# A change to a kernel

A Trainium2 kernel in Tile for eight cores. Each change is traced through the code before it is run; then its result is given, and at the end why.

## The inputs

From the reference program:

~~~python
D_MODEL = 1024
BATCH = 1
SEQ = 256
DEPTH = 2
N_MIXERS = 2
N_POOL_LAYERS = (DEPTH + 1) // 2
N_DN_LAYERS = DEPTH // 2
RMS_EPS = 1e-6
POOL_WINDOWS = (2, 4, 8, 16)
POOL_GROUPS = len(POOL_WINDOWS)
POOL_GROUP_DIM = D_MODEL // POOL_GROUPS
DN_HEAD_DIM = 128
DN_HEADS = D_MODEL // DN_HEAD_DIM
DN_KEY_DIM = DN_HEADS * DN_HEAD_DIM
DN_CONV = 4
DN_CHUNK = 64
DN_IN_DIM = 4 * DN_KEY_DIM + 2 * DN_HEADS
DENSE_FF = 2816
N_EXPERTS = 8
TOP_K = 2
EXPERT_FF = 3584
kernel_name = "hybrid_pool_gdn_moe_trunk"
_drawn_inputs = setup_float32
def setup_float32(seed: int = 0) -> dict:
    key = jax.random.key(0)
    ks = jax.random.split(key, 24)
    f32 = jnp.float32
    D = D_MODEL
    NP, ND = N_POOL_LAYERS, N_DN_LAYERS
    def nrm(k, shape, fan_in):
        return jax.random.normal(k, shape, f32) * (fan_in ** -0.5)
    def gain(k, shape):
        return 1.0 + 0.05 * jax.random.normal(k, shape, f32)
    dt = jnp.exp(jax.random.uniform(ks[10], (ND, DN_HEADS), f32,
                                    minval=math.log(1e-3), maxval=math.log(1e-1)))
    return {
        "x": jax.random.normal(ks[0], (BATCH, SEQ, D), f32),
        "norm_mix_g": gain(ks[1], (DEPTH, D)),
        "norm_ffn_g": gain(ks[2], (DEPTH, D)),
        "pool_w_in": nrm(ks[3], (NP, D, D), D),
        "pool_w_group": nrm(ks[4], (NP, POOL_GROUPS, POOL_GROUP_DIM, POOL_GROUP_DIM), POOL_GROUP_DIM),
        "pool_scale": gain(ks[5], (NP, D)),
        "dn_w_in": nrm(ks[6], (ND, D, DN_IN_DIM), D),
        "dn_conv_w": nrm(ks[7], (ND, DN_CONV, 3 * DN_KEY_DIM), DN_CONV),
        "dn_a_log": jnp.log(jax.random.uniform(ks[8], (ND, DN_HEADS), f32, minval=1.0, maxval=16.0)),
        "dn_dt_bias": dt + jnp.log(-jnp.expm1(-dt)),
        "dn_norm_g": gain(ks[9], (ND, DN_HEAD_DIM)),
        "dn_w_out": nrm(ks[11], (ND, DN_KEY_DIM, D), DN_KEY_DIM),
        "ffn_w_gate": nrm(ks[12], (NP, D, DENSE_FF), D),
        "ffn_w_up": nrm(ks[13], (NP, D, DENSE_FF), D),
        "ffn_w_down": nrm(ks[14], (NP, DENSE_FF, D), DENSE_FF),
        "moe_router_w": nrm(ks[15], (ND, D, N_EXPERTS), D),
        "moe_router_b": 0.01 * jax.random.normal(ks[16], (ND, N_EXPERTS), f32),
        "moe_w_gate": nrm(ks[17], (ND, N_EXPERTS, D, EXPERT_FF), D),
        "moe_w_up": nrm(ks[18], (ND, N_EXPERTS, D, EXPERT_FF), D),
        "moe_w_down": nrm(ks[19], (ND, N_EXPERTS, EXPERT_FF, D), EXPERT_FF),
        "final_norm_g": gain(ks[20], (D,)),
    }
def setup_float32(seed=0):
    import zlib
    import numpy as np
    out = dict(_drawn_inputs(seed))
    spreads = {}
    factors = {'moe_router_b': 2.815}
    for name, (base, spread) in spreads.items():
        noise = np.random.default_rng([zlib.crc32(name.encode()), seed]).standard_normal(out[name].shape)
        drawn = base * np.exp(spread * noise) if base else spread * noise
        out[name] = __import__('jax').numpy.asarray(drawn.astype(out[name].dtype))
    for name, factor in factors.items():
        out[name] = (out[name] * factor).astype(out[name].dtype)
    return out
def setup_inputs():
    return {k: jnp.asarray(v).astype(jnp.bfloat16) for k, v in setup_float32(0).items()}
~~~

## The kernel

This version passes the check below. Parts that the changes do not touch are left out, as marked.

~~~python
import numpy as np
import ml_dtypes
import concourse.bass as bass
from concourse import mybir
ALL = ("core_a", "core_b", "hbm")
F32 = mybir.dt.float32
BF = mybir.dt.bfloat16
I32 = mybir.dt.int32
OP = mybir.AluOpType
AF = mybir.ActivationFunctionType
GROUPS = [list(range(8))]
EPS = 1e-6
CAP = 96
def input_shard_spec():
# ... lines 15 to 24 left out
        "moe_w_gate": (None, ALL, None, None),
        "moe_w_up": (None, ALL, None, None),
        "moe_w_down": (None, ALL, None, None),
# ... lines 28 to 66 stand in the diff
        w = (2, 4, 8, 16)[c // 2]
        for o in range(256):
            lo = max(0, o - w + 1)
            band[c, lo : o + 1, o] += 1.0 / min(o + 1, w)
        band[c, t, t] -= 1.0
# ... lines 72 to 96 stand in the diff
            mybir.DependencyInfo(kind, mybir.DependencyReason.DATA),
            reason=why,
        )
    since, tabled = [], [None]
    def act(*a, **kw):
        d = S.activation(*a, **kw)
        if tabled[0] is not None:
            link(d, tabled[0], mybir.DependencyClass.NoSync, "table")
        since.append(d)
        return d
    def table(name):
        p = S.preload_act_table_set(name)
        for d in since:
            link(p, d, mybir.DependencyClass.NoSync, "table")
        if tabled[0] is not None:
            link(p, tabled[0], mybir.DependencyClass.NoSync, "table")
# ... lines 113 to 115 left out
    def wload(out_, in_, dep=None):
        d = nc.sync.dma_start(out=out_, in_=in_)
        if dep is not None:
            link(d, dep, mybir.DependencyClass.Sync, "pace")
        if last_w[0] is not None:
            link(d, last_w[0], mybir.DependencyClass.NoSync, "order")
# ... lines 122 to 128 stand in the diff
    hT = [persist.tile([128, 8, 256], BF, name="hT%d" % i, tag="hT", bufs=2) for i in range(2)]
    hown = persist.tile([128, 256], F32, name="hown")
    ones_1 = persist.tile([128, 128], BF, name="ones_1")
    ones8 = persist.tile([8, 128], F32, name="ones8")
    epsc = persist.tile([128, 1], F32, name="epsc")
    rc = persist.tile([128, 2], F32, name="rc")
    rows = []
    rw = persist.tile([128, 8, 9], BF, name="rw")
# ... lines 137 to 145 stand in the diff
    dn = tc.alloc_tile_pool(name="dn", bufs=1, side="right")
    rb = dn.tile([128, 256], F32, name="rb")
# ... lines 148 to 154 stand in the diff
        for _ in range(2 * n):
            d = T.matmul(p_[:, 0:w], ones_1[:], ones_1[:, 0:w], start=True, stop=True)
            if dep is not None:
                link(d, dep, mybir.DependencyClass.NoSync, "warm")
            dep = d
        return dep
    V.memset(ones_1[:], 1.0)
    warm(18, None)
    xs = early.tile([128, 2, 1024], BF, name="xs", tag="xs")
    grow = early.tile([32, 128], BF, name="grow")
    crow = early.tile([12, 128], BF, name="crow")
    xo = early.tile([128, 2, 128], BF, name="xo")
    pw = early.tile([128, 8, 256], BF, name="pw")
    band = early.tile([128, 2, 256], BF, name="band")
    pg = early.tile([128, 2, 128], BF, name="pg")
# ... lines 170 to 193 stand in the diff
    mix_g0 = gains[:, 0:8]
    gown = persist.tile([128, 3], F32, name="gown")
    for i, row in enumerate((16, 8, 24)):
        V.tensor_copy(gown[:, i : i + 1], gains[:, bass.ds(pid + row, 1)])
# ... lines 198 to 201 left out
    act(junks[:, 0, :], xs[:, 0, :], AF.Square, accum_out=ss0[:, 0:1])
    for k in range(8):
        ps = ptile([128, 256], BF)
        for tt in range(2):
            T.transpose(ps[:, tt * 128 : tt * 128 + 128], xs[:, tt, k * 128 : k * 128 + 128], ident[:])
# ... lines 207 to 214 left out
    for tt in range(2):
        ps = ptile([128, 256])
# ... lines 217 to 220 left out
    for j in range(2):
        ps = ptile([128, 256])
        for tt in range(2):
            T.matmul(ps[:], u[:, tt, j * 128 : j * 128 + 128], band[:, tt, :], start=tt == 0, stop=tt == 1)
        if j:
            act(mT[:, j, :], ps[:], AF.Copy)
# ... lines 227 to 232 stand in the diff
    act(xoT[:], ps[:], AF.Copy)
    scf = early.tile([128, 1], F32, name="scf")
    V.tensor_copy(scf[:], scol[:])
    ps = ptile([128, 256])
    for j in range(2):
        T.matmul(ps[:], pg[:, j, :], mT[:, j, :], start=j == 0, stop=j == 1)
    V.scalar_tensor_tensor(hown[:], ps[:], scf[:], xoT[:], OP.mult, OP.add)
    def share(i, dst, nwarm=0):
        rows.append(persist.tile([8, 256], F32, name="rows%d" % i, tag="rows", bufs=2))
        rown = persist.tile([1, 256], F32, name="rown%d" % i, tag="rown")
        hsend = persist.tile([128, 256], BF, name="hsend%d" % i, tag="hsend")
        V.tensor_scalar(hsend[:], hown[:], gown[:, i : i + 1], None, OP.mult)
        act(sqo[:], hown[:], AF.Square)
        p_ = ptile([1, 256])
        mm = T.matmul(p_[:], ones_1[:, 0:1], sqo[:], start=True, stop=True)
        if nwarm:
            warm(nwarm, mm)
        mark = act(rown[:], p_[:], AF.Copy)
        with tc.collective(replica_groups=GROUPS, shared_outs=[dst, rows[i][:]], sems=2) as cc:
            a = cc.remote_dma_broadcast_einops(dst, hsend[:], remote_sem=cc.sems[0], repeat="R p f -> S p R f")
            b = cc.remote_dma_broadcast_einops(rows[i][:], rown[:], remote_sem=cc.sems[1], repeat="R p f -> S (R p) f")
# ... lines 254 to 256 left out
    def rms_row(i):
        p_ = ptile([128, 256])
        T.matmul(p_[:], ones8[:], rows[i][:], start=True, stop=True)
        act(lrow[:], p_[:], AF.Ln, scale=1.0 / 1024, bias=epsc[:])
        act(rb[:], lrow[:], AF.Exp, scale=-0.5)
    def rms_col(i, lc):
        p_ = ptile([128, 2])
        for tt in range(2):
            T.matmul(p_[:, tt : tt + 1], rows[i][:, tt * 128 : tt * 128 + 128], ones8[:, 0:1], start=True, stop=True)
        act(lc[:], p_[:], AF.Ln, scale=1.0 / 1024, bias=epsc[:])
        act(rc[:], lc[:], AF.Exp, scale=-0.5)
    mark = share(0, hT[0][:], 12)
# ... lines 269 to 286 left out
    with tc.collective(replica_groups=GROUPS, shared_outs=[facts[:]], sems=3) as cc:
        incs = []
        for m in range(3):
            n = min(128, 352 - 128 * m)
            ps = ptile([128, 2, 256])
            for i, w in enumerate((fgate, fup)):
                for k in range(8):
                    mm = T.matmul(ps[0:n, i, :], w[:, k, m:256:2] if m < 2 else w[:, k, 256:352], hT[0][:, k, :], start=k == 0, stop=k == 7)
# ... lines 295 to 299 left out
            mark = V.tensor_tensor(fact[0:n, m, :], sg[0:n], gu[0:n, 1, :], OP.mult)
            incs.append(
                cc.remote_dma_broadcast_einops(
                    facts[0:n, m], fact[0:n, m, :], remote_sem=cc.sems[m], repeat="R p f -> S p R f"
# ... lines 304 to 316 left out
    ps = ptile([128, 256])
# ... lines 318 to 322 left out
    mark = share(1, hT[1][:], 16)
    early.release()
    latel = tc.alloc_tile_pool(name="latel", bufs=1, side="left", reuse_waits="tile")
    gate_w.append(latel.tile([128, 8, 896], BF, name="gw3"))
    up_w.append(latel.tile([128, 8, 896], BF, name="uw3"))
# ... lines 328 to 342 left out
    def pump(n, dep):
        for _ in range(min(n, len(pending))):
            o_, i_ = pending.pop(0)
            wload(o_, i_, dep)
            dep = None
    def idle(d):
        link(d, mark, mybir.DependencyClass.NoSync, "idle")
        return d
# ... lines 351 to 357 stand in the diff
    dtb2 = dn.tile([128, 2], F32, name="dtb2")
    G.memset(dtb2[:], 0.0)
    idle(V.tensor_copy(dtb2[:, 0:1], dtb[:]))
    cwf = dn.tile([128, 12], F32, name="cwf")
    ps = ptile([128, 12], BF)
# ... lines 363 to 372 stand in the diff
    G.memset(onesp[:, 0], 1.0)
# ... lines 374 to 383 stand in the diff
    h2 = hT[1]
    def flat(t):
        return t[:].rearrange("p a b -> p (a b)")
    def project(s):
        p_ = ptile([128, 256])
# ... lines 389 to 517 stand in the diff
        T.matmul(px[:, tt, :], ident[:], ident[:], start=True, stop=False)
        T.matmul(px[:, tt, :], ident[:], N1[:, tt, :], start=False, stop=False)
        T.matmul(px[:, tt, :], ident[:], N2[:, tt, :], start=False, stop=False)
        T.matmul(px[:, tt, :], B1[:, tt, :], N2[:, tt, :], start=False, stop=True)
    B4, N4, X1 = dtile("B4"), dtile("N4"), dtile("X1")
# ... lines 523 to 535 stand in the diff
        T.matmul(px[:, tt, :], ident[:], X1[:, tt, :], start=True, stop=False)
        T.matmul(px[:, tt, :], B4[:, tt, :], X1[:, tt, :], start=False, stop=True)
# ... lines 538 to 559 stand in the diff
    py = ptile([128, 384])
# ... lines 561 to 668 stand in the diff
            T.matmul(ps[:, tt, :], dwout[:, k, :], oTs[:, tt, k, :], start=k == 0, stop=k == 7)
    V.tensor_tensor(hown[:], flat(ps), hown[:], OP.add)
    hT.append(persist.tile([128, 8, 256], BF, name="hT2", tag="hT", bufs=2))
    mark = share(2, hT[2][:], 16)
    dn.release()
    later = tc.alloc_tile_pool(name="later", bufs=1, side="right", reuse_waits="tile")
    down_w.append(later.tile([128, 2, 28, 256], BF, name="dw1"))
    idsel = later.tile([128, 1024], BF, name="idsel")
# ... lines 677 to 683 stand in the diff
            ins["final_norm_g"].rearrange("(o c) -> o c", o=4)[q : q + 1, :].broadcast_to([32, 256]),
        )
    pending += down_chunks(2) + down_chunks(3)
# ... lines 687 to 689 left out
    acts = later.tile([128, 28, CAP], BF, name="acts", tag="acts")
    extra = persist.tile([128, 2, 1024], BF, name="extra", tag="hT", bufs=2)
    rl = later.tile([128, 2], F32, name="rl")
    rms_col(2, rl)
    psl = ptile([128, 2, 9])
    for tt in range(2):
# ... lines 696 to 698 left out
    for tt in range(2):
        ps = ptile([128, 1024], BF)
        for k in range(8):
            mm = T.transpose(ps[:, k * 128 : k * 128 + 128], h3[:, k, tt * 128 : tt * 128 + 128], ident[:])
# ... lines 703 to 707 left out
    sel = later.tile([128, 2], F32, name="sel")
    selb = later.tile([128, 2], BF, name="selb")
    for tt in range(2):
        V.scalar_tensor_tensor(L[:, tt, :], psl[:, tt, :], rc[:, tt : tt + 1], rbf[:], OP.mult, OP.add)
    for tt in range(2):
        V.scalar_tensor_tensor(eqm[:, tt, :], L[:, tt, 0:8], L[:, tt, 8:9], mlow[:], OP.is_equal, OP.mult)
        V.scalar_tensor_tensor(eqm[:, tt, :], L[:, tt, 0:8], L[:, tt, 8:9], eqm[:, tt, :], OP.is_gt, OP.add)
    V.tensor_reduce(rank[:], eqm[:], mybir.AxisListType.X, OP.add)
# ... lines 716 to 722 stand in the diff
    V.tensor_copy(pos[:], pspos[:])
    Pm = later.tile([128, 2, CAP], BF, name="Pm")
    Pgm = later.tile([128, 2, CAP], BF, name="Pgm")
    PgT = later.tile([CAP, 256], BF, name="PgT")
    X = later.tile([128, 8, CAP], BF, name="X", tag="X")
    partA = persist.tile([128, 2, 768], BF, name="partA", tag="hT", bufs=2)
    partB = later.tile([128, 2, 256], BF, name="partB")
    gt = later.tile([128, 2], F32, name="gt")
    pos2 = later.tile([128, 2], F32, name="pos2")
# ... lines 732 to 738 stand in the diff
            for k in range(4):
                for tt in range(2):
                    kk = 4 * half + k
                    g_ = T.matmul(px[:, k, :], hn[:, tt, kk * 128 : kk * 128 + 128], Pm[:, tt, :], start=tt == 0, stop=tt == 1)
            if half:
                act(X[:, 4:8, :], px[:], AF.Copy)
            else:
                V.tensor_copy(X[:, 0:4, :], px[:])
        return g_
    def gated():
        for tt in range(2):
            V.tensor_scalar(Pgm[:, tt, :], Pm[:, tt, :], gt[:, tt : tt + 1], None, OP.mult)
        pt = ptile([CAP, 256], BF)
        for tt in range(2):
            T.transpose(pt[:, tt * 128 : tt * 128 + 128], Pgm[:, tt, :], ident[:])
        V.tensor_copy(PgT[:], pt[:])
    def gate_up(lo=0, hi=28):
# ... lines 756 to 783 left out
        for tt in range(2):
# ... lines 785 to 802 left out
    for tt in range(2):
# ... lines 804 to 814 left out
    parts = [partA[:, :, 0:256], partA[:, :, 256:512], partA[:, :, 512:768], partB[:]]
# ... lines 816 to 828 left out
    with cmp.Else():
        gate_up()
        down_all(parts, False, True)
    table("natural_log_exp_and_others")
    recvA = later.tile([128, 2, 768], BF, name="recvA", tag="hn")
    recvB = later.tile([128, 2, 256], BF, name="recvB", tag="X")
    with tc.collective(replica_groups=GROUPS, shared_outs=[recvA[:], recvB[:]], sems=2) as cc:
        pat = "R (S p) t f -> S (R p) t f"
        ia = cc.remote_dma_broadcast_einops(recvA[:], partA[:], remote_sem=cc.sems[0], rearrange=pat)
        ib = cc.remote_dma_broadcast_einops(recvB[:], partB[:], remote_sem=cc.sems[1], rearrange=pat)
        cc.wait_inc(cc.sems[0], ia, acquire=[recvA[:]])
        cc.wait_inc(cc.sems[1], ib, acquire=[recvB[:]])
    pf = ptile([128, 256])
# ... lines 842 to 853 stand in the diff
    act(fr[:], psr[:], AF.Ln, scale=1.0 / 1024, bias=epsc[:])
    act(fr[:], fr[:], AF.Exp, scale=-0.5)
    fin = later.tile([128, 256], BF, name="fin")
    V.scalar_tensor_tensor(fin[:], pf[:], fr[:], fg[:], OP.mult, OP.mult)
    fall = later.tile([128, 8, 256], BF, name="fall", tag="acts")
    with tc.collective(replica_groups=GROUPS, shared_outs=[fall[:]], sems=1) as cc:
        inc = cc.remote_dma_broadcast_einops(fall[:], fin[:], remote_sem=cc.sems[0], repeat="R p f -> S p R f")
# ... lines 861 to 870 left out
~~~

## The check

Each version is built for the chip and then run in the instruction-level simulator with its race detector on. The run must end, and the outputs must be finite and agree with the reference within bounds. A version can fail by a data race, a semaphore race, a deadlock, NaN or inf, wrong values, a read of memory that it has not written, or a refusal by the build. The simulator fills memory that was never written with NaN and refuses most reads of bytes that still belong to an earlier tile. Tile gives a tile its slot at its first write; tiles of one tag take their slots in the order in which the code first writes them, while other ready work may be reordered; a deadlock over slots is found when the kernel is built. The race detector takes semaphore waits and drains, with what follows from them, as order. Queue order serves between TensorE's matmuls and transposes, except in the row-tile case below; on another engine it does not order a compute instruction's write after an earlier compute instruction's read, whatever the distance. It also counts as data races, when nothing orders them, two engines on one PSUM bank and 32-partition quadrant, reads included; two matmuls from different row tiles of one tiling mode into one bank and quadrant; and two Pool instructions in which different Q7 cores both read or both write the same 16 partitions, the cores being counted from each operand's start partition. A wait on an engine's compute instruction covers its earlier compute instructions. Most reads of SBUF or PSUM bytes last written under another tensor's name are refused, padding included.

## Change 1, to the kernel above

~~~diff
--- before.py
+++ after.py
@@ -28,39 +28,6 @@
     }
 def _tables():
     bf = ml_dtypes.bfloat16
-    i = np.arange(128)
-    I, J = i[:, None], i[None, :]
-    cols = {}
-    parts = []
-    at = 0
-    def add(name, a):
-        nonlocal at
-        a = np.asarray(a, np.float32)
-        assert a.shape[0] == 128
-        cols[name] = (at, at + a.shape[1])
-        at += a.shape[1]
-        parts.append(a)
-    def twice(a):
-        return np.concatenate([a, a], 1)
-    bd = I // 16 == J // 16
-    add("uincl", (I <= J))
-    add("nlow", twice(np.where(I > J, 0.0, -1e30)))
-    add("nup", twice(np.where(I < J, 0.0, -1e30)))
-    add("nupi", twice(np.where(I <= J, 0.0, -1e30)))
-    add("bd", bd)
-    for s in (16, 32, 64):
-        off = (I // (2 * s) == J // (2 * s)) & (I // s != J // s)
-        add("off%d" % s, off)
-    split = at
-    add("ustrict", (I < J))
-    add("iota", np.broadcast_to(J, (128, 128)))
-    for tt in range(2):
-        m = np.zeros((128, 32))
-        for r in range(128):
-            m[r, 2 * (r % 16) + tt] = 1
-        add("sel%d" % tt, m)
-    add("pair", I % 32 == J % 32)
-    const = np.concatenate(parts, 1).astype(bf)
     t = np.arange(256)
     band = np.zeros((8, 256, 256), np.float32)
     for c in range(8):
@@ -72,25 +39,35 @@
     mlow = np.zeros((8, 8), np.float32)
     for c in range(8):
         mlow[c, :c] = 1
-    wide = np.zeros((128, 1920), np.float32)
-    wide[i, 896 + i] = 1
-    return const, cols, band.astype(bf), mlow, wide.astype(bf), split
+    return band.astype(bf), mlow
 def kernel(tc, ins, outs):
     nc = tc.nc
-    V, S, T, G = nc.vector, nc.scalar, nc.tensor, nc.gpsimd
-    const_np, cols, band_np, mlow_np, wide_np, split = _tables()
-    const_d = nc.inline_tensor(const_np, name="k_const")
-    ident_d = nc.inline_tensor(np.eye(128).astype(ml_dtypes.bfloat16), name="k_ident")
+    band_np, mlow_np = _tables()
     band_d = nc.inline_tensor(band_np, name="k_band")
     mlow_d = nc.inline_tensor(mlow_np, name="k_mlow")
-    wide_d = nc.inline_tensor(wide_np, name="k_wide")
     pid = nc.partition_id()
     x, out = ins["x"], outs[0]
     persist = tc.alloc_tile_pool(name="persist", bufs=1)
     psum = tc.alloc_tile_pool(name="psum", bufs=1, space=bass.MemoryType.PSUM)
-    def ptile(shape, dt=F32, tag="ps", bufs=8):
+    def ptile(shape, dt=F32, tag="ps", bufs=7):
         return psum.tile(shape, dt, tag=tag, bufs=bufs, name="ps")
     last_w = [None]
+    class Pinned:
+        def __init__(self, eng):
+            self.eng, self.held, self.last = eng, False, None
+        def hold(self, on):
+            self.held, self.last = on, None
+        def __getattr__(self, name):
+            f = getattr(self.eng, name)
+            def call(*a, **kw):
+                d = f(*a, **kw)
+                if self.held:
+                    if self.last is not None:
+                        link(d, self.last, mybir.DependencyClass.NoSync, "order")
+                    self.last = d
+                return d
+            return call
+    V, S, T, G = (Pinned(e) for e in (nc.vector, nc.scalar, nc.tensor, nc.gpsimd))
     def link(d, dep, kind, why):
         tc.add_manual_dep(
             d.ins, dep.ins.name,
@@ -122,7 +99,6 @@
         last_w[0] = d
         return d
     ident = persist.tile([128, 128], BF, name="ident")
-    ctab = persist.tile([128, const_np.shape[1] - split], BF, name="ctab")
     gains = persist.tile([128, 32], F32, name="gains")
     gate_w = [persist.tile([128, 8, 896], BF, name="gw%d" % i) for i in range(3)]
     up_w = [persist.tile([128, 8, 896], BF, name="uw%d" % i) for i in range(3)]
@@ -137,9 +113,18 @@
     rbf = persist.tile([128, 9], F32, name="rbf")
     rbias = persist.tile([128, 8], BF, name="rbias")
     mlow = persist.tile([128, 8], F32, name="mlow")
-    def C(name):
-        a, b = cols[name]
-        return ctab[:, a - split : b - split] if a >= split else dtab[:, a:b]
+    def keep(t_, base, mult, pattern, fill, op=OP.is_ge):
+        G.affine_select(out=t_, in_=t_, compare_op=op, fill=fill, base=base, pattern=pattern, channel_multiplier=mult)
+    def upper(t_, strict, fill):
+        keep(t_, -strict, -1, [[1, 128]], fill)
+    def lower(t_, strict, fill):
+        keep(t_, -strict, 1, [[-1, 128]], fill)
+    def blocks(t_, n, fill):
+        keep(t_, 0, 1, [[-n, 128 // n], [0, n]], fill)
+        keep(t_, n - 1, -1, [[n, 128 // n], [0, n]], fill)
+    G.memset(ident[:], 1.0)
+    upper(ident[:], 0, 0.0)
+    lower(ident[:], 0, 0.0)
     G.memset(epsc[:], EPS)
     G.memset(ones8[:], 1.0)
     early = tc.alloc_tile_pool(name="early", bufs=1, side="left")
@@ -148,7 +133,6 @@
     lrow = dn.tile([128, 256], F32, name="lrow")
     lcol = dn.tile([128, 2], F32, name="lcol")
     sqo = dn.tile([128, 256], BF, name="sqo")
-    dtab = dn.tile([128, split], BF, name="dtab")
     table("natural_log_exp_and_others")
     def warm(n, dep, w=128):
         p_ = ptile([128, 128])
@@ -170,24 +154,49 @@
     scol = early.tile([128, 1], BF, name="scol")
     alog = dn.tile([128, 1], BF, name="alog")
     dtb = dn.tile([128, 1], BF, name="dtb")
-    ng = dn.tile([128, 128], BF, name="ng")
+    ng = dn.tile([128, 1], BF, name="ng")
     fgate = early.tile([128, 8, 352], BF, name="fgate")
     fup = early.tile([128, 8, 352], BF, name="fup")
     dwin = dn.tile([128, 8, 528], BF, name="dwin")
     dwout = dn.tile([128, 8, 128], BF, name="dwout")
     nc.sync.dma_start(out=xs[:, 0, :], in_=x[0, 0:128, :])
-    nc.scalar.dma_start(out=ident[:], in_=ident_d[:, :])
     nc.scalar.dma_start(out=xs[:, 1, :], in_=x[0, 128:256, :])
     nc.sync.dma_start(out=grow[0:16, :], in_=ins["norm_mix_g"].rearrange("l (k p) -> (l k) p", p=128))
     nc.sync.dma_start(out=grow[16:32, :], in_=ins["norm_ffn_g"].rearrange("l (k p) -> (l k) p", p=128))
     wload(pw[:], ins["pool_w_in"][0].rearrange("(k p) c -> p k c", p=128))
     wload(band[:], band_d[bass.ds(pid, 1)].rearrange("o (k p) t -> p (o k) t", p=128))
-    wload(xo[:], x[0].rearrange("(a p) d -> p a d", p=128)[:, :, bass.ds(pid * 128, 128)])
     wload(pg[:], ins["pool_w_group"][0, 0].rearrange("(k p) c -> p k c", p=128))
     wload(scol[:], ins["pool_scale"].rearrange("o c -> c o"))
-    wload(dtab[:], const_d[:, 0:split])
     wload(fgate[:], ins["ffn_w_gate"][0].rearrange("(k p) c -> p k c", p=128))
     wload(fup[:], ins["ffn_w_up"][0].rearrange("(k p) c -> p k c", p=128))
+    def mask(name, value, pool=dn):
+        t_ = pool.tile([128, 128], BF, name=name)
+        G.memset(t_[:], value)
+        return t_
+    NEG = -1e30
+    uincl = mask("uincl", 1.0)
+    upper(uincl[:], 0, 0.0)
+    nlow = mask("nlow", 0.0)
+    lower(nlow[:], 1, NEG)
+    nupb = mask("nupb", 0.0)
+    upper(nupb[:], 1, NEG)
+    blocks(nupb[:], 16, NEG)
+    nupi = mask("nupi", 0.0)
+    upper(nupi[:], 0, NEG)
+    bds = [mask("bd%d" % n, 1.0) for n in (16, 32, 64, 128)]
+    for t_, n in zip(bds, (16, 32, 64)):
+        blocks(t_[:], n, 0.0)
+    offs = [dn.tile([128, 128], BF, name="off%d" % n) for n in (16, 32, 64)]
+    for i in range(3):
+        G.tensor_tensor(offs[i][:], bds[i + 1][:], bds[i][:], OP.subtract)
+    ustrict = mask("ustrict", 1.0, persist)
+    upper(ustrict[:], 1, 0.0)
+    iota = persist.tile([128, 128], BF, name="iota")
+    m16 = persist.tile([128, 16], F32, name="m16")
+    m32 = persist.tile([128, 32], F32, name="m32")
+    sels = [persist.tile([128, 32], BF, name="sel%d" % i) for i in range(2)]
+    for t_ in sels:
+        G.memset(t_[:], 0.0)
     ps = ptile([128, 32], BF)
     T.transpose(ps[:], grow[:], ident[0:32, 0:32])
     V.tensor_copy(gains[:], ps[:])
@@ -227,6 +236,7 @@
         else:
             V.tensor_copy(mT[:, j, :], ps[:])
     xoT = early.tile([128, 256], F32, name="xoT")
+    V.tensor_copy(xo[:], xs[:, :, bass.ds(pid * 128, 128)])
     ps = ptile([128, 256], BF)
     for tt in range(2):
         T.transpose(ps[:, tt * 128 : tt * 128 + 128], xo[:, tt, :], ident[:])
@@ -351,7 +361,6 @@
     dwab = dn.tile([128, 8, 2], BF, name="dwab")
     idle(V.tensor_copy(dwab[:, :, 0], dwin[:, :, bass.ds(pid + 520, 1)].rearrange("p a o -> p (a o)")))
     idle(V.tensor_scalar(dwab[:, :, 1], dwin[:, :, bass.ds(pid + 512, 1)].rearrange("p a o -> p (a o)"), -1.0, None, OP.mult))
-    idle(V.tensor_copy(dwin[:, :, 512:514], dwab[:]))
     expa = dn.tile([128, 2], F32, name="expa")
     idle(act(expa[:, 0:1], alog[:], AF.Exp))
     idle(V.tensor_scalar(expa[:, 1:2], expa[:, 0:1], -1.0, None, OP.mult))
@@ -363,10 +372,10 @@
     T.transpose(ps[:], crow[:], ident[0:12, 0:12])
     idle(V.tensor_copy(cwf[:], ps[:]))
     dg = dn.tile([128, 12, 128], BF, name="dg")
-    for i in (1, 4, 7, 10, 0, 3, 6, 9, 2, 5, 8, 11):
+    for i in (1, 4, 7, 10):
         idle(V.tensor_scalar(dg[:, i, :], ident[:], cwf[:, i : i + 1], None, OP.mult))
     uneg = dn.tile([128, 128], F32, name="uneg")
-    idle(V.tensor_scalar(uneg[:], C("uincl"), expa[:, 1:2], None, OP.mult))
+    idle(V.tensor_scalar(uneg[:], uincl[:], expa[:, 1:2], None, OP.mult))
     aneg = dn.tile([128, 128], F32, name="aneg")
     idle(V.tensor_copy(aneg[:], expa[:, 1:2].broadcast_to([128, 128])))
     onesp = dn.tile([128, 2, 128], F32, name="onesp")
@@ -374,10 +383,16 @@
     G.memset(onesp[:, 1], -1.0)
     spad = dn.tile([128, 3, 260], BF, name="spad")
     G.memset(spad[:], 0.0)
-    wload(ng[:], ins["dn_norm_g"].broadcast_to([128, 128]), mark)
+    epsq = dn.tile([128, 128], BF, name="epsq")
+    G.memset(epsq[:], 128 * 128 * EPS)
+    epso = dn.tile([128, 1], F32, name="epso")
+    G.memset(epso[:], 128 * EPS * EPS)
+    ngf = dn.tile([128, 1], F32, name="ngf")
+    for i in (2, 5, 8, 11, 0, 3, 6, 9):
+        idle(G.tensor_scalar(dg[:, i, :], ident[:], cwf[:, i : i + 1], None, OP.mult))
+    wload(ng[:], ins["dn_norm_g"].rearrange("o c -> c o"), mark)
     wload(dwout[:], ins["dn_w_out"][0].rearrange("(k p) c -> p k c", p=128))
     wload(rw[:, :, 0:8], ins["moe_router_w"][0].rearrange("(k p) c -> p k c", p=128))
-    wload(ctab[:], const_d[:, split:])
     wload(rbias[:], ins["moe_router_b"].broadcast_to([128, 8]))
     wload(mlow[:], mlow_d[bass.ds(pid, 1), :].broadcast_to([128, 8]))
     pump(15, None)
@@ -389,129 +404,143 @@
         for k in range(8):
             T.matmul(p_[:], dwin[:, k, s * 128 : s * 128 + 128], h2[:, k, :], start=k == 0, stop=k == 7)
         return p_
-    rms_row(1)
-    pk = project(1)
-    rms_col(1, lcol)
-    psz = ptile([128, 2, 130])
-    for tt in range(2):
-        for k in range(8):
-            T.matmul(psz[:, tt, :], h2[:, k, tt * 128 : tt * 128 + 128], dwin[:, k, 384:514], start=k == 0, stop=k == 7)
-    V.tensor_tensor(spad[:, 1, 4:260], pk[:], rb[:], OP.mult)
-    xab = dn.tile([128, 2, 2], F32, name="xab")
-    for tt in range(2):
-        V.scalar_tensor_tensor(xab[:, tt, :], psz[:, tt, 128:130], rc[:, tt : tt + 1], dtb2[:], OP.mult, OP.add)
-    nab = dn.tile([128, 2, 2], F32, name="nab")
-    nabi = V.scalar_tensor_tensor(nab[:], xab[:], -1.0, xab[:], OP.mult, OP.min)
-    act(nab[:], nab[:], AF.Exp)
-    act(nab[:], nab[:], AF.Ln, bias=1.0)
-    sp = dn.tile([128, 2, 2], F32, name="sp")
-    V.scalar_tensor_tensor(sp[:], xab[:], 0.0, nab[:], OP.max, OP.add)
-    act3 = dn.tile([128, 3, 256], BF, name="act3")
+    def filler(n, w=128):
+        for _ in range(n):
+            T.matmul(wps[:, 0:w], ones_1[:], ones_1[:, 0:w], start=True, stop=True)
+    def both(m):
+        return m.unsqueeze(1).broadcast_to([128, 2, 128])
+    def coeff(ones, rhs, m_):
+        p_ = ptile([128, 2, 128])
+        T.matmul(flat(p_), ones, flat(rhs), start=True, stop=False)
+        for tt in range(2):
+            T.matmul(p_[:, tt, :], ident[:], m_, start=False, stop=tt == 1)
+        return p_
+    def expo(name, p_, bias):
+        e_ = dn.tile([128, 2, 128], BF, name=name)
+        for tt in range(2):
+            act(e_[:, tt, :], p_[:, tt, :], AF.Exp, bias=bias[:, tt : tt + 1])
+        return e_
     def conv(s):
         p_ = ptile([128, 256])
         for j in range(4):
             T.matmul(p_[:], dg[:, j * 3 + s, :], spad[:, s, 1 + j : 257 + j], start=j == 0, stop=j == 3)
         return p_
-    def sigm(src, shape, e=None):
-        if e is None:
-            e = dn.tile([128, 256], F32, name="sge", tag="sge", bufs=3)
-        e_ = e[:].rearrange("p (a b) -> p a b", a=2) if len(shape) == 3 else e[:]
-        act(e_, src, AF.Exp, scale=-1.0)
-        act(e[:], e[:], AF.Ln, bias=1.0)
-        act(e[:], e[:], AF.Exp, scale=-1.0)
-        return e
-    pck = conv(1)
-    e = sigm(pck[:], [128, 256])
-    V.tensor_tensor(act3[:, 1, :], e[:], pck[:], OP.mult)
-    pq_ = project(0)
-    pv = project(2)
-    d = V.tensor_tensor(spad[:, 2, 4:260], pv[:], rb[:], OP.mult)
-    link(d, nabi, mybir.DependencyClass.NoSync, "order")
-    pcv = conv(2)
-    d = V.tensor_tensor(spad[:, 0, 4:260], pq_[:], rb[:], OP.mult)
-    link(d, nabi, mybir.DependencyClass.NoSync, "order")
-    pcq = conv(0)
-    sqk = dn.tile([128, 2, 256], BF, name="sqk")
-    V.tensor_tensor(sqk[:, 1, :], act3[:, 1, :], act3[:, 1, :], OP.mult)
-    nsb = dn.tile([128, 2], F32, name="nsb")
-    V.tensor_scalar(nsb[:], sp[:, :, 1], -1.0, None, OP.mult)
-    a1 = dn.tile([128, 2, 128], F32, name="a1")
-    a2 = dn.tile([128, 2, 128], F32, name="a2")
-    for tt in range(2):
-        V.tensor_scalar(a1[:, tt, :], uneg[:], sp[:, tt, 0:1], None, OP.mult)
-    for tt in range(2):
-        V.scalar_tensor_tensor(a2[:, tt, :], ident[:], nsb[:, tt : tt + 1], a1[:, tt, :], OP.mult, OP.add)
-    pgc = ptile([128, 4])
-    T.matmul(pgc[:, 0:2], uneg[:], sp[:, :, 0], start=True, stop=True)
-    T.matmul(pgc[:, 2:3], aneg[:], sp[:, 0, 0:1], start=True, stop=True)
-    gcs = dn.tile([128, 3], F32, name="gcs")
-    V.tensor_copy(gcs[:], pgc[:, 0:3])
-    ngc = dn.tile([128, 2], F32, name="ngc")
-    V.tensor_scalar(ngc[:], pgc[:, 0:2], -1.0, None, OP.mult)
-    alc = dn.tile([128, 2], F32, name="alc")
-    V.tensor_tensor(alc[:], gcs[:, 0:2], nsb[:], OP.add)
-    def both(m):
-        return m.unsqueeze(1).broadcast_to([128, 2, 128])
-    def coeff(name, ones, rhs, mask, bias):
-        p_ = ptile([128, 2, 128])
-        T.matmul(flat(p_), ones, flat(rhs), start=True, stop=False)
-        T.matmul(flat(p_), ident[:], C(mask), start=False, stop=True)
-        e_ = dn.tile([128, 2, 128], BF, name=name)
-        for tt in range(2):
-            act(e_[:, tt, :], p_[:, tt, :], AF.Exp, bias=bias[:, tt : tt + 1])
-        return e_
-    pkn = ptile([128, 256])
-    T.matmul(pkn[:], ones_1[:], sqk[:, 1, :], start=True, stop=True)
-    krow = dn.tile([128, 256], F32, name="krow", tag="sge", bufs=3)
-    act(krow[:], pkn[:], AF.Ln, bias=epsc[:])
-    act(krow[:], krow[:], AF.Exp, scale=-0.5)
-    kn = dn.tile([128, 256], BF, name="kn")
-    V.tensor_tensor(kn[:], act3[:, 1, :], krow[:], OP.mult)
-    E = coeff("E", onesp[:, 1], a1, "nlow", alc)
-    ET = coeff("ET", onesp[:, 0], a2, "nup", ngc)
-    zr = dn.tile([128, 2, 128], F32, name="zr")
-    V.tensor_tensor(zr[:], psz[:, :, 0:128], rc[:].unsqueeze(2).broadcast_to([128, 2, 128]), OP.mult)
-    Eb = dn.tile([128, 2, 128], BF, name="Eb")
-    ETb = dn.tile([128, 2, 128], BF, name="ETb")
-    V.tensor_tensor(Eb[:], E[:], both(C("bd")), OP.mult)
-    V.tensor_tensor(ETb[:], ET[:], both(C("bd")), OP.mult)
-    psg = ptile([128, 2, 128])
-    for tt in range(2):
-        c = slice(tt * 128, tt * 128 + 128)
-        T.matmul(psg[:, tt, :], kn[:, c], kn[:, c], start=True, stop=True)
-    def dtile(name, bufs=1, w=128):
-        return dn.tile([128, 2, w], BF, name=name, tag=name, bufs=bufs)
+    def sg_tile():
+        return dn.tile([128, 256], F32, name="sge", tag="sge", bufs=3)
+    def sg1(e_, src):
+        act(e_[:], src, AF.Exp, scale=-1.0)
+    def sg2(e_):
+        act(e_[:], e_[:], AF.Ln, bias=1.0)
+    def sg3(e_):
+        act(e_[:], e_[:], AF.Exp, scale=-1.0)
+    def dtile(name, w=128):
+        return dn.tile([128, 2, w], BF, name=name)
     def evac(eng, dst, src, scale=1.0):
         if eng is S:
             act(dst, src, AF.Copy, scale=scale)
         else:
             V.tensor_copy(dst, src)
-    B1, N1 = dtile("B1"), dtile("N1")
+    act3 = dn.tile([128, 3, 256], BF, name="act3")
+    xab = dn.tile([128, 2, 2], F32, name="xab")
+    nab = dn.tile([128, 2, 2], F32, name="nab")
+    sp = dn.tile([128, 2, 2], F32, name="sp")
+    nsb = dn.tile([128, 2], F32, name="nsb")
+    a1 = dn.tile([128, 2, 128], F32, name="a1")
+    a2 = dn.tile([128, 2, 128], F32, name="a2")
+    gcs = dn.tile([128, 3], F32, name="gcs")
+    ngc = dn.tile([128, 2], F32, name="ngc")
+    alc = dn.tile([128, 2], F32, name="alc")
+    sqk = dn.tile([128, 256], BF, name="sqk")
+    sqq = dn.tile([128, 256], BF, name="sqq")
+    krow = dn.tile([128, 256], F32, name="krow")
+    kn = dn.tile([128, 256], BF, name="kn")
+    beta = dn.tile([128, 2], F32, name="beta")
+    kds = dn.tile([128, 1], F32, name="kds")
+    bg1 = dn.tile([128, 1], F32, name="bg1")
+    kdec = dn.tile([128, 128], BF, name="kdec")
+    bb = dn.tile([128, 384], BF, name="bb")
+    wps = psum.tile([128, 128], F32, tag="wps", bufs=1, name="wps")
+    for e_ in (V, S, T):
+        e_.hold(True)
+    rms_row(1)
+    pk = project(1)
+    V.tensor_tensor(spad[:, 1, 4:260], pk[:], rb[:], OP.mult)
+    rms_col(1, lcol)
+    pab = ptile([128, 2, 2])
+    for tt in range(2):
+        for k in range(8):
+            T.matmul(pab[:, tt, :], h2[:, k, tt * 128 : tt * 128 + 128], dwab[:, k, :], start=k == 0, stop=k == 7)
+    for tt in range(2):
+        V.scalar_tensor_tensor(xab[:, tt, :], pab[:, tt, :], rc[:, tt : tt + 1], dtb2[:], OP.mult, OP.add)
+    V.scalar_tensor_tensor(nab[:], xab[:], -1.0, xab[:], OP.mult, OP.min)
+    act(nab[:], nab[:], AF.Exp)
+    act(nab[:], nab[:], AF.Ln, bias=1.0)
+    V.scalar_tensor_tensor(sp[:], xab[:], 0.0, nab[:], OP.max, OP.add)
+    pck = conv(1)
+    ek = sg_tile()
+    sg1(ek, pck[:])
+    V.tensor_scalar(nsb[:], sp[:, :, 1], -1.0, None, OP.mult)
+    for tt in range(2):
+        V.tensor_scalar(a1[:, tt, :], uneg[:], sp[:, tt, 0:1], None, OP.mult)
+    sg2(ek)
+    sg3(ek)
+    pv = project(2)
+    pgc = ptile([128, 4])
+    T.matmul(pgc[:, 0:2], uneg[:], sp[:, :, 0], start=True, stop=True)
+    T.matmul(pgc[:, 2:3], aneg[:], sp[:, 0, 0:1], start=True, stop=True)
+    V.tensor_copy(gcs[:], pgc[:, 0:3])
+    V.tensor_scalar(ngc[:], pgc[:, 0:2], -1.0, None, OP.mult)
+    V.tensor_tensor(alc[:], gcs[:, 0:2], nsb[:], OP.add)
+    pe_ = coeff(onesp[:, 1], a1, nlow[:])
+    V.tensor_tensor(act3[:, 1, :], ek[:], pck[:], OP.mult)
+    V.tensor_tensor(sqk[:], act3[:, 1, :], act3[:, 1, :], OP.mult)
+    pkn = ptile([128, 256])
+    T.matmul(pkn[:], ones_1[:], sqk[:], start=True, stop=True)
+    for tt in range(2):
+        V.scalar_tensor_tensor(a2[:, tt, :], ident[:], nsb[:, tt : tt + 1], a1[:, tt, :], OP.mult, OP.add)
+    act(krow[:], pkn[:], AF.Ln, bias=epsc[:])
+    act(krow[:], krow[:], AF.Exp, scale=-0.5)
+    pet = coeff(onesp[:, 0], a2, nupb[:])
+    E = expo("E", pe_, alc)
+    V.tensor_tensor(spad[:, 2, 4:260], pv[:], rb[:], OP.mult)
+    V.tensor_tensor(kn[:], act3[:, 1, :], krow[:], OP.mult)
+    pcv = conv(2)
+    psg = ptile([128, 2, 128])
+    for tt in range(2):
+        c = slice(tt * 128, tt * 128 + 128)
+        T.matmul(psg[:, tt, :], kn[:, c], kn[:, c], start=True, stop=True)
+    ETb = expo("ETb", pet, ngc)
+    ev = sg_tile()
+    sg1(ev, pcv[:])
+    Eb = dtile("Eb")
+    V.tensor_tensor(Eb[:], E[:], both(bds[0][:]), OP.mult)
+    B1, N1, M = dtile("B1"), dtile("N1"), dtile("M")
     V.scalar_tensor_tensor(B1[:], psg[:], -1.0, Eb[:], OP.mult, OP.mult)
     V.scalar_tensor_tensor(N1[:], psg[:], -1.0, ETb[:], OP.mult, OP.mult)
-    M = dtile("M")
     V.scalar_tensor_tensor(M[:], psg[:], -1.0, E[:], OP.mult, OP.mult)
+    C3 = [dtile("C%d" % n) for n in (16, 32, 64)]
+    for t_, o_ in zip(C3, offs):
+        G.tensor_tensor(t_[:], M[:], both(o_[:]), OP.mult)
     def square(Bx, Nx, both=True):
         pa = ptile([128, 2, 128])
         pb = ptile([128, 2, 128]) if both else None
         for tt in range(2):
             T.matmul(pa[:, tt, :], Nx[:, tt, :], Bx[:, tt, :], start=True, stop=True)
-            if both:
+        if both:
+            for tt in range(2):
                 T.matmul(pb[:, tt, :], Bx[:, tt, :], Nx[:, tt, :], start=True, stop=True)
         return pa, pb
-    ev = sigm(pcv[:], [128, 256])
     pa, pb = square(B1, N1)
     B2, N2 = dtile("B2"), dtile("N2")
     evac(S, B2[:], pa[:])
     evac(V, N2[:], pb[:])
-    eq_ = sigm(pcq[:], [128, 256])
-    V.tensor_tensor(act3[:, 2, :], ev[:], pcv[:], OP.mult)
-    beta = dn.tile([128, 2], F32, name="beta")
-    act(beta[:], nsb[:], AF.Exp)
-    kds = dn.tile([128, 1], F32, name="kds")
-    act(kds[:], ngc[:, 0:1], AF.Exp, bias=gcs[:, 2:3])
-    bg1 = dn.tile([128, 1], F32, name="bg1")
-    act(bg1[:], alc[:, 1:2], AF.Exp)
+    sg2(ev)
+    sg3(ev)
+    pq_ = ptile([128, 256])
+    def qpart(lo, hi):
+        for k in range(lo, hi):
+            T.matmul(pq_[:], dwin[:, k, 0:128], h2[:, k, :], start=k == 0, stop=k == 7)
+    qpart(0, 4)
     pa, pb = square(B2, N2)
     px = ptile([128, 2, 128])
     for tt in range(2):
@@ -523,13 +552,11 @@
     evac(S, B4[:], pa[:])
     evac(V, N4[:], pb[:])
     evac(V, X1[:], px[:])
-    ptk = ptile([128, 4, 128], BF)
-    for tt in range(2):
-        T.transpose(ptk[:, tt, :], kn[:, tt * 128 : tt * 128 + 128], ident[:])
-    for tt in range(2):
-        T.transpose(ptk[:, 2 + tt, :], act3[:, 2, tt * 128 : tt * 128 + 128], ident[:])
-    kdec = dn.tile([128, 128], BF, name="kdec")
-    bb = dn.tile([128, 384], BF, name="bb")
+    V.tensor_tensor(act3[:, 2, :], ev[:], pcv[:], OP.mult)
+    act(beta[:], nsb[:], AF.Exp)
+    act(kds[:], ngc[:, 0:1], AF.Exp, bias=gcs[:, 2:3])
+    act(bg1[:], alc[:, 1:2], AF.Exp)
+    qpart(4, 8)
     pa, _ = square(B4, N4, False)
     px = ptile([128, 2, 128])
     for tt in range(2):
@@ -538,22 +565,23 @@
     B8, X2 = dtile("B8"), dtile("X2")
     evac(S, B8[:], pa[:])
     evac(V, X2[:], px[:])
-    V.tensor_scalar(kdec[:], ptk[:, 0, :], kds[:], None, OP.mult)
+    V.tensor_tensor(spad[:, 0, 4:260], pq_[:], rb[:], OP.mult)
+    ptk = ptile([128, 4, 128], BF)
+    for tt in range(2):
+        T.transpose(ptk[:, tt, :], kn[:, tt * 128 : tt * 128 + 128], ident[:])
+    for tt in range(2):
+        T.transpose(ptk[:, 2 + tt, :], act3[:, 2, tt * 128 : tt * 128 + 128], ident[:])
     act(bb[:, 256:384], ptk[:, 1, :], AF.Copy, scale=bg1[:])
-    for tt in range(2):
-        act(bb[:, tt * 128 : tt * 128 + 128], ptk[:, 2 + tt, :], AF.Copy, scale=beta[:, tt : tt + 1])
-    C3 = [dtile("C%d" % s) for s in (16, 32, 64)]
-    for t_, s in zip(C3, (16, 32, 64)):
-        G.tensor_tensor(t_[:], M[:], both(C("off%d" % s)), OP.mult)
-    zg = dn.tile([128, 2, 128], F32, name="zg")
-    sigm(zr[:].rearrange("p a b -> p (a b)"), [128, 256], zg[:].rearrange("p a b -> p (a b)"))
     px = ptile([128, 2, 128])
     for tt in range(2):
         T.matmul(px[:, tt, :], ident[:], X2[:, tt, :], start=True, stop=False)
         T.matmul(px[:, tt, :], B8[:, tt, :], X2[:, tt, :], start=False, stop=True)
     P16 = dtile("P16")
-    evac(V, P16[:, 0], px[:, 0])
-    evac(S, P16[:, 1], px[:, 1])
+    evac(V, P16[:], px[:])
+    for tt in range(2):
+        act(bb[:, tt * 128 : tt * 128 + 128], ptk[:, 2 + tt, :], AF.Copy, scale=beta[:, tt : tt + 1])
+    V.tensor_scalar(kdec[:], ptk[:, 0, :], kds[:], None, OP.mult)
+    pcq = conv(0)
     def rhs(y, tt):
         return y[:, 0:128] if tt == 0 else y[:, 128:384]
     pe, ps32, ps64 = (ptile([128, 2, 128]) for _ in range(3))
@@ -561,108 +589,130 @@
     for tt in range(2):
         T.matmul(pe[:, tt, :], ident[:], ident[:], start=True, stop=False)
         T.matmul(pe[:, tt, :], C3[0][:, tt, :], P16[:, tt, :], start=False, stop=True)
+    for tt in range(2):
         T.matmul(ps32[:, tt, :], P16[:, tt, :], C3[1][:, tt, :], start=True, stop=True)
+    for tt in range(2):
         T.matmul(ps64[:, tt, :], P16[:, tt, :], C3[2][:, tt, :], start=True, stop=True)
+    for tt in range(2):
+        T.matmul(rhs(py, tt), P16[:, tt, :], rhs(bb, tt), start=True, stop=True)
     E16, S32, S64 = dtile("E16"), dtile("S32"), dtile("S64")
+    y16 = dn.tile([128, 384], BF, name="y16")
     evac(V, E16[:], pe[:])
     evac(S, S32[:], ps32[:])
     evac(V, S64[:], ps64[:])
-    for tt in range(2):
-        T.matmul(rhs(py, tt), P16[:, tt, :], rhs(bb, tt), start=True, stop=True)
-    y16 = dn.tile([128, 384], BF, name="y16")
     evac(S, y16[:], py[:])
-    V.tensor_tensor(act3[:, 0, :], eq_[:], pcq[:], OP.mult)
+    eq = sg_tile()
+    sg1(eq, pcq[:])
+    pz = project(3)
     pe, ps64 = (ptile([128, 2, 128]) for _ in range(2))
     py = ptile([128, 384])
     for tt in range(2):
         T.matmul(pe[:, tt, :], ident[:], ident[:], start=True, stop=False)
         T.matmul(pe[:, tt, :], S32[:, tt, :], E16[:, tt, :], start=False, stop=True)
+    for tt in range(2):
         T.matmul(ps64[:, tt, :], E16[:, tt, :], S64[:, tt, :], start=True, stop=True)
+    for tt in range(2):
+        T.matmul(rhs(py, tt), E16[:, tt, :], rhs(y16, tt), start=True, stop=True)
     E32, S64b = dtile("E32"), dtile("S64b")
+    y32 = dn.tile([128, 384], BF, name="y32")
     evac(V, E32[:], pe[:])
     evac(S, S64b[:], ps64[:])
-    for tt in range(2):
-        T.matmul(rhs(py, tt), E16[:, tt, :], rhs(y16, tt), start=True, stop=True)
-    y32 = dn.tile([128, 384], BF, name="y32")
     evac(V, y32[:], py[:])
-    G.tensor_tensor(zr[:], zr[:], ng[:].unsqueeze(1).broadcast_to([128, 2, 128]), OP.mult)
-    G.tensor_tensor(flat(zg), flat(zr), flat(zg), OP.mult)
-    QD = coeff("QD", onesp[:, 0], a1, "nupi", ngc)
+    sg2(eq)
+    sg3(eq)
+    zr = dn.tile([128, 256], F32, name="zr")
+    V.tensor_copy(ngf[:], ng[:])
+    V.tensor_tensor(zr[:], pz[:], rb[:], OP.mult)
+    pqd = coeff(onesp[:, 0], a1, nupi[:])
     pe = ptile([128, 2, 128])
     py = ptile([128, 384])
     for tt in range(2):
         T.matmul(pe[:, tt, :], ident[:], ident[:], start=True, stop=False)
         T.matmul(pe[:, tt, :], S64b[:, tt, :], E32[:, tt, :], start=False, stop=True)
+    for tt in range(2):
         T.matmul(rhs(py, tt), E32[:, tt, :], rhs(y32, tt), start=True, stop=True)
     E64 = dtile("E64")
+    y64 = dn.tile([128, 384], BF, name="y64")
     evac(V, E64[:], pe[:])
-    y64 = dn.tile([128, 384], BF, name="y64")
     evac(S, y64[:], py[:])
+    V.tensor_tensor(act3[:, 0, :], eq[:], pcq[:], OP.mult)
+    ez = sg_tile()
+    sg1(ez, zr[:])
+    QD = expo("QD", pqd, ngc)
     pgr = ptile([128, 128])
     T.matmul(pgr[:], onesp[:, 0], a1[:, 1, :], start=True, stop=True)
+    pv0 = ptile([128, 128])
+    T.matmul(pv0[:], E64[:, 0, :], y64[:, 0:128], start=True, stop=True)
+    pw1 = ptile([128, 128])
+    T.matmul(pw1[:], y64[:, 256:384], E64[:, 1, :], start=True, stop=True)
+    pq = ptile([128, 2, 128])
+    for tt in range(2):
+        c = slice(tt * 128, tt * 128 + 128)
+        T.matmul(pq[:, tt, :], kn[:, c], act3[:, 0, c], start=True, stop=True)
+    vn0 = dn.tile([128, 128], BF, name="vn0")
+    V.tensor_copy(vn0[:], pv0[:])
+    w1 = dn.tile([128, 128], BF, name="w1")
+    act(w1[:], pw1[:], AF.Copy, scale=-1.0)
     egr = dn.tile([128, 128], F32, name="egr")
     act(egr[:], pgr[:], AF.Exp)
-    V.tensor_tensor(sqk[:, 0, :], act3[:, 0, :], act3[:, 0, :], OP.mult)
-    pq = ptile([128, 2, 128])
-    for tt in range(2):
-        c = slice(tt * 128, tt * 128 + 128)
-        T.matmul(pq[:, tt, :], kn[:, c], act3[:, 0, c], start=True, stop=True)
-    V.tensor_copy(rw[:, :, 8:9], rw[:, :, bass.ds(pid, 1)])
-    V.tensor_copy(rbf[:, 0:8], rbias[:])
-    V.tensor_copy(rbf[:, 8:9], rbias[:, bass.ds(pid, 1)])
-    pv0 = ptile([128, 128])
-    T.matmul(pv0[:], E64[:, 0, :], y64[:, 0:128], start=True, stop=True)
-    vn0 = dn.tile([128, 128], BF, name="vn0")
-    V.tensor_copy(vn0[:], pv0[:])
-    pw1 = ptile([128, 128])
-    T.matmul(pw1[:], y64[:, 256:384], E64[:, 1, :], start=True, stop=True)
-    w1 = dn.tile([128, 128], BF, name="w1")
-    act(w1[:], pw1[:], AF.Copy, scale=-1.0)
     qkd = dn.tile([128, 2, 128], BF, name="qkd")
     V.tensor_tensor(qkd[:], pq[:], QD[:], OP.mult)
     pst = ptile([128, 128])
     T.matmul(pst[:], kdec[:], vn0[:], start=True, stop=True)
     st = dn.tile([128, 128], BF, name="st")
     V.tensor_copy(st[:], pst[:])
-    qg = dn.tile([128, 128], BF, name="qg")
-    V.tensor_tensor(qg[:], act3[:, 0, 128:256], egr[:], OP.mult)
-    pqn = ptile([128, 2])
-    for tt in range(2):
-        T.matmul(pqn[:, tt : tt + 1], sqk[:, 0, tt * 128 : tt * 128 + 128], ones_1[:, 0:1], start=True, stop=True)
-    qeps = dn.tile([128, 2], F32, name="qeps")
-    V.tensor_scalar(qeps[:], pqn[:], 128 * EPS, 128 * EPS * EPS, OP.mult, OP.add)
+    sg2(ez)
+    sg3(ez)
     po = [ptile([128, 128]) for _ in range(2)]
-    T.matmul(po[0][:], qkd[:, 0, :], vn0[:], start=True, stop=True)
+    T.matmul(po[0][:], vn0[:], qkd[:, 0, :], start=True, stop=True)
     pv1 = ptile([128, 128])
     T.matmul(pv1[:], E64[:, 1, :], y64[:, 128:256], start=True, stop=False)
     T.matmul(pv1[:], w1[:], st[:], start=False, stop=True)
+    qg = dn.tile([128, 128], BF, name="qg")
+    V.tensor_tensor(qg[:], act3[:, 0, 128:256], egr[:], OP.mult)
     vn1 = dn.tile([128, 128], BF, name="vn1")
     V.tensor_copy(vn1[:], pv1[:])
-    T.matmul(po[1][:], qg[:], st[:], start=True, stop=False)
-    T.matmul(po[1][:], qkd[:, 1, :], vn1[:], start=False, stop=True)
+    V.tensor_tensor(sqq[:], act3[:, 0, :], act3[:, 0, :], OP.mult)
+    zg = dn.tile([128, 256], F32, name="zg")
+    V.scalar_tensor_tensor(zg[:], zr[:], ngf[:], ez[:], OP.mult, OP.mult)
+    T.matmul(po[1][:], st[:], qg[:], start=True, stop=False)
+    T.matmul(po[1][:], vn1[:], qkd[:, 1, :], start=False, stop=True)
     oT = dn.tile([128, 2, 128], BF, name="oT")
-    og = dn.tile([128, 2, 128], BF, name="og")
-    so = dn.tile([128, 2], F32, name="so")
-    ro = dn.tile([128, 2], F32, name="ro")
-    oj = dn.tile([128, 128], BF, name="oj")
+    osq = dn.tile([128, 256], BF, name="osq")
+    oz = dn.tile([128, 256], F32, name="oz")
+    ro = dn.tile([128, 256], F32, name="ro")
     oTs = persist.tile([128, 2, 8, 128], BF, name="oTs", tag="hT", bufs=2)
     with tc.collective(replica_groups=GROUPS, shared_outs=[oTs[:]], sems=2) as cc:
         incs = []
         for tt in range(2):
-            act(oj[:], po[tt][:], AF.Square, accum_out=so[:, tt : tt + 1])
-            act(ro[:, tt : tt + 1], so[:, tt : tt + 1], AF.Ln, scale=1.0 / 128, bias=qeps[:, tt : tt + 1])
-            act(ro[:, tt : tt + 1], ro[:, tt : tt + 1], AF.Exp, scale=-0.5)
-            V.scalar_tensor_tensor(og[:, tt, :], po[tt][:], ro[:, tt : tt + 1], zg[:, tt, :], OP.mult, OP.mult)
-            ps = ptile([128, 128], BF)
-            mm = T.transpose(ps[:], og[:, tt, :], ident[:])
-            mark = V.tensor_copy(oT[:, tt, :], ps[:])
+            c = slice(tt * 128, tt * 128 + 128)
+            act(osq[:, c], po[tt][:], AF.Square)
+            V.tensor_tensor(oz[:, c], po[tt][:], zg[:, c], OP.mult)
+            pn = ptile([128, 128])
+            T.matmul(pn[:], epsq[:], sqq[:, c], start=True, stop=False)
+            mm = T.matmul(pn[:], ones_1[:], osq[:, c], start=False, stop=True)
+            act(ro[:, c], pn[:], AF.Ln, scale=1.0 / 128, bias=epso[:])
+            act(ro[:, c], ro[:, c], AF.Exp, scale=-0.5)
+            mark = V.tensor_tensor(oT[:, tt, :], oz[:, c], ro[:, c], OP.mult)
             incs.append(
                 cc.remote_dma_broadcast_einops(oTs[:, tt], oT[:, tt, :], remote_sem=cc.sems[tt], repeat="R p f -> S p R f")
             )
+        for e_ in (V, S, T):
+            e_.hold(False)
         for tt in range(2):
             cc.wait_inc(cc.sems[tt], incs[tt], acquire=[oTs[:, tt]])
     warm(14, mm)
     pump(1, mark)
+    pi = ptile([128, 128])
+    T.matmul(pi[:], ones_1[:], ustrict[:], start=True, stop=True)
+    idle(V.tensor_copy(iota[:], pi[:]))
+    idle(V.tensor_reduce(m16[:], ident[:].rearrange("p (b i) -> p i b", i=16), mybir.AxisListType.X, OP.add))
+    idle(V.tensor_reduce(m32[:], ident[:].rearrange("p (b i) -> p i b", i=32), mybir.AxisListType.X, OP.add))
+    for tt in range(2):
+        idle(V.tensor_copy(sels[tt][:, tt::2], m16[:]))
+    idle(V.tensor_copy(rw[:, :, 8:9], rw[:, :, bass.ds(pid, 1)]))
+    idle(V.tensor_copy(rbf[:, 0:8], rbias[:]))
+    idle(V.tensor_copy(rbf[:, 8:9], rbias[:, bass.ds(pid, 1)]))
     ps = ptile([128, 2, 128])
     for tt in range(2):
         for k in range(8):
@@ -677,7 +727,8 @@
     fg = later.tile([128, 256], BF, name="fg")
     hob = later.tile([128, 256], BF, name="hob")
     pump(99, mark)
-    wload(idsel[:], wide_d[:, bass.ds(896 - pid * 128, 1024)])
+    G.memset(idsel[:], 0.0)
+    V.tensor_copy(idsel[:, bass.ds(pid * 128, 128)], ident[:])
     for q in range(4):
         wload(
             fg[32 * q : 32 * q + 32, :],
@@ -716,7 +767,7 @@
     V.tensor_scalar(selb[:], rank[:], 1.5, None, OP.is_lt)
     V.tensor_scalar(sel[:], rank[:], 1.5, None, OP.is_lt)
     pspos = ptile([128, 4])
-    T.matmul(pspos[:, 0:2], C("ustrict"), selb[:], start=True, stop=False)
+    T.matmul(pspos[:, 0:2], ustrict[:], selb[:], start=True, stop=False)
     T.matmul(pspos[:, 1:2], ones_1[:], selb[:, 0:1], start=False, stop=True)
     T.matmul(pspos[:, 2:4], ones_1[:], selb[:], start=True, stop=True)
     pos = later.tile([128, 4], F32, name="pos")
@@ -732,7 +783,7 @@
     cnt = later.tile([128, 1], I32, name="cnt")
     def choose(pos_):
         for tt in range(2):
-            V.tensor_scalar(Pm[:, tt, :], C("iota")[:, 0:CAP], pos_[:, tt : tt + 1], sel[:, tt : tt + 1], OP.is_equal, OP.mult)
+            V.tensor_scalar(Pm[:, tt, :], iota[:, 0:CAP], pos_[:, tt : tt + 1], sel[:, tt : tt + 1], OP.is_equal, OP.mult)
     def gather():
         for half in range(2):
             px = ptile([128, 4, CAP])
@@ -842,12 +893,12 @@
     for q in range(4):
         for tt in range(2):
             src = recvA[:, tt, q * 256 : q * 256 + 256] if q < 3 else recvB[:, tt, :]
-            T.matmul(pf[32 * q : 32 * q + 32, :], C("sel%d" % tt), src, start=tt == 0, stop=tt == 1, tile_position=(0, 32 * q))
+            T.matmul(pf[32 * q : 32 * q + 32, :], sels[tt][:], src, start=tt == 0, stop=tt == 1, tile_position=(0, 32 * q))
     fj = later.tile([128, 256], BF, name="fj")
     fs = later.tile([128, 1], F32, name="fs")
     act(fj[:], pf[:], AF.Square, accum_out=fs[:])
     pairf = later.tile([128, 128], F32, name="pairf")
-    V.tensor_copy(pairf[:], C("pair"))
+    V.tensor_copy(pairf[:].rearrange("p (b i) -> p b i", i=32), m32[:].unsqueeze(1).broadcast_to([128, 4, 32]))
     psr = ptile([128, 1])
     T.matmul(psr[:], pairf[:], fs[:], start=True, stop=True)
     fr = later.tile([128, 1], F32, name="fr")
~~~

### Trace

**Step 1. The diff, hunk by hunk.**
- `_tables`: only `band` and `mlow` remain. The constant, identity and wide tables go.
- `ptile` drops to `bufs=7`. `Pinned` wraps V, S, T and G and chains NoSync edges while held.
- `ctab` (persist) and `dtab` (dn) go. `ident` is built with `G.memset` and `affine_select`.
- New masks: `uincl`, `nlow`, `nupb`, `nupi`, four `bd`, three `off` (dn); `ustrict`, `iota`, `m16`, `m32`, `sels` (persist).
- `xo` is copied from `xs` instead of loaded. `ng` becomes [128,1].
- `dg` is split between V and G. `epsq`, `epso` and `ngf` are new.
- The delta-net section is reordered under `hold(True)`, with the output transposed and `wps` as an eighth bank.
- `krow`, `osq`, `oz` and a full-width `ro` are separate dn tiles. `og`, `oj`, `so`, `qeps` and `ET` go.
- `iota`, `sels`, `rw` and `rbf` are finished after the collective. `idsel` and `pairf` are built on chip.

**Step 2. Mask values.** `keep` evaluates base + mult·p + pattern. `upper(t,0)` keeps j−p ≥ 0, and `lower(t,1)` keeps p−j−1 ≥ 0. `ident` keeps j ≥ p and then p ≥ j, which is the diagonal. `blocks(t,16)` keeps 0 ≤ p−16b ≤ 15. `off16` is `bd32` minus `bd16`; `off64` is all ones minus `bd64`. Each 2-D pattern counts 128 elements; the Trainium skill does not say whether its dimensions must mirror the operand's. Every mask tile has its own memset before the first read.

**Step 3. Late constants.** `pi` is ones times `ustrict`: column j sums to j, at most 127 and exact in BF16. `m16[p,i]` is 1 where p%16 = i; placed at `tt::2` it reproduces column 2(p%16)+tt. `m32` broadcast four times gives `pair`. `idsel` has its one at column 128·pid+p, as the wide slice had.

**Step 4. Are seven banks too few under pinned T order?** A cycle needs a T write waiting on a tile whose last reader needs later T work.
- First stretch, at `pet`: at most `pck`, `pv`, `pgc`, `pe_`, `pkn`, `pet` = 6, and the readers run on S and V without later T work.
- Middle, at the second `square`: `pcv`, `pq_`, `pa`, `pb`, `px` = 5. `B2` and `N2` must already be evacuated.
- At the four-way group: `pcq`, `pe`, `ps32`, `ps64`, `py` = 5, with `ptk` 6.
- At `pz`: 6, all evacuated by V and S.

No cycle appears here. `wps` reserves the eighth bank. `filler` is never called in the printed lines, so `wps` is neither written nor read.

**Step 5. PSUM groups.** In `coeff` the flat matmul with `start=True` covers 256 columns, then each half accumulates with `start=False`. The bits are set, so both halves add. `pab` finishes tt=0 before tt=1 starts, and clearing bits leaves data.

**Step 6. Transposed output.** `T.matmul(po[0][:], vn0[:], qkd[:, 0, :])` gives [value, token]. `zr` is scaled by `rb`, and `ngf` is per partition. `epsq` gives 128·128·EPS·Σq²; scaled by 1/128 with `epso`, it matches the old `qeps`.

**Step 7. Races and new Pool work.** `G.tensor_scalar` and `G.tensor_tensor` touch SBUF only and start at partition 0. The `xs` tag's other users, if any, are in left-out lines, so the new late read of `xs` stays open there.

**Step 8. Does SBUF still hold it?** Bytes per partition, rounded to 32, at the moment persist, latel and dn coexist.
- persist: six `gw`/`uw` at 14336 = 86016; `ident` 256; `gains` 128; `hT` 8192; `hown` 1024; `ones_1` 256; `ones8` 512; `epsc` and `rc` 64; `rw` 160; `rbf`, `rbias`, `mlow`, `gown` 160; new constants 832; `rows`, `rown`, `hsend` 3584. Sum 101184.
- latel: `gw3` and `uw3` 28672. `dw1` is 28672 and takes half of the 1024 output columns. A sibling for `down_chunks(0)` and `(1)` must exist before `later`; its line is left out. With it, 57344.

**Step 9. dn after the change.**
- `rb`, `lrow`, `lcol`, `sqo` 2592; small loads 96; `dwin` 8448; `dwout` 2048; masks 2816.
- `dwab`, `dtb2`, `cwf`, `expa` 160; `dg` 3072; `uneg`, `aneg`, `onesp` 2048; `spad` 1568; `epsq`, `epso`, `ngf` 320.
- `act3` 1536; seven small tiles 224; `a1`, `a2` 2048; `sqk`, `sqq` 1024; `krow` 1024; `kn` 512; `beta`, `kds`, `bg1` 96.
- `kdec`, `bb` 1024; `sge` 3072; `E`, `ETb`, `Eb`, `QD` 2048; twenty `dtile`s 10240; three `y` 2304.
- `zr`, `zg` 2048; five [128,128] BF16 1280; `egr`, `qkd` 1024; `oT`, `osq`, `oz`, `ro` 3072.

Sum 55744. Total 101184 + 57344 + 55744 = 214272.

**Step 10. Against the limit.** The Trainium skill's SBUF page gives about 208 KiB usable on trn2: 212992. The new total is 1280 bytes over. Old version: persist 101248 (`ctab` 896 against 832). In dn the change adds 3904 (`krow`, `osq`, `oz`, wide `ro`, `epsq`, `epso`, `ngf`) and drops 1568 (`ET`, `og`, `oj`, `so`, `qeps`, old `ro`, `ng` shrink), so old dn was 53408. Old total 212000, which fits by 992. The growth of 2272 exceeds that slack. The weak points are the unseen sibling of `dw1` and the approximate limit.

**Step 11. Weighing.** Values, bank lifetimes and ordering close on the printed lines. The open items are the space sum, the unseen `xs` users and the 2-D select pattern. An overrun would be met first and on every schedule. The forecast is a build refusal for lack of SBUF space, held with moderate confidence; should the limit be looser, a pass is likely, with the late `xs` read the riskiest access.

Verdict before the run: the build refuses it (chance of passing: 45 in 100).

### Result

The version was refused by the build.

~~~text
ValueError: Not enough space for pool "latel" with 56 kb per partition, max_allocated=0 in MemoryType.SB. There was 54.59375 kb per partition left
Pool allocated at kernel.py:335
~~~

## Why change 1 failed

Another version passed the same check. Against the failing version:

~~~diff
--- before.py
+++ after.py
@@ -426,7 +426,7 @@
             T.matmul(p_[:], dg[:, j * 3 + s, :], spad[:, s, 1 + j : 257 + j], start=j == 0, stop=j == 3)
         return p_
     def sg_tile():
-        return dn.tile([128, 256], F32, name="sge", tag="sge", bufs=3)
+        return dn.tile([128, 256], F32, name="sge", tag="sge", bufs=2)
     def sg1(e_, src):
         act(e_[:], src, AF.Exp, scale=-1.0)
     def sg2(e_):
@@ -452,7 +452,7 @@
     alc = dn.tile([128, 2], F32, name="alc")
     sqk = dn.tile([128, 256], BF, name="sqk")
     sqq = dn.tile([128, 256], BF, name="sqq")
-    krow = dn.tile([128, 256], F32, name="krow")
+    krow = lrow
     kn = dn.tile([128, 256], BF, name="kn")
     beta = dn.tile([128, 2], F32, name="beta")
     kds = dn.tile([128, 1], F32, name="kds")
~~~

The build runs out of SBUF when it places `latel`. At that point `persist` and `dn` are both live, and `early` has just been released.

The message asks for 56 KiB (57344 bytes) and finds 54.59375 KiB (55904), so 1440 bytes are missing. The printed tiles give 101184 bytes for `persist` and 55744 for `dn`.

The change enlarges `dn` by 2304 bytes. It adds `krow` as its own tile (1024; before it was one of the three `sge` slots), `osq` 512, `oz` 1024, a full-width `ro` 1024, `epsq` 256, `epso` 32 and `ngf` 32. It removes `ET` 512, `og` 512, `oj` 256, `so`, `qeps` and the old `ro` 96, and 224 of `ng`. The eleven masks cost 2816 bytes, the same as `dtab`. In `persist` the new constants take 832 bytes against 896 for `ctab`. Net growth is 2240 bytes, so the earlier kernel fitted with about 800 to spare.

The repair is a cure. `bufs=2` on `sge` frees 1024 bytes, and `krow = lrow` frees another 1024 by reusing a tile whose data was consumed when `rms_row(1)` wrote `rb`. That is 2048 against 1440. The deciding rule is the message's: a pool must fit in the bytes left per partition.

On a chip. The build refuses this version, so no program exists and nothing reaches a chip.

The trace in hindsight. The forecast was right. Steps 8 to 10 decided it.

Step 10 is false in places. It "drops 1568"; the listed tiles sum to 1600. Old dn is therefore 53440, not "53408"; the old total is 212032, not "212000"; it fits 212992 by 960, not "by 992" (by the message about 800); growth is 2240, not "2272". "1280 bytes over" is 1440 by the message, because the printed tiles and the 55904 bytes left come to 212832, 160 short of the 212992 assumed; the printed lines do not explain the 160.

Step 8 rested on a left-out line for `dw1`'s sibling; the 56 KiB request bears out its 57344.

Step 2's "Every mask tile has its own memset before the first read" does not hold for the three `off` tiles: they have no memset, and `G.tensor_tensor` writes them first. They are still written before they are read.

The passing version keeps the select patterns of step 2 and the late `xs` read of step 7, so the check accepts both.

To carry over. When a restructuring gives a tile that shared a tag its own slot and widens small statistics to full rows, add up in bytes all pools live when the next large pool is allocated, removed tiles included.
